# A change to a kernel

A Trainium2 kernel in raw Bass. Each change is traced through the code before it is run; then its result is given, and at the end why.

## The inputs

From the reference program:

~~~python
D_MODEL = 1024
BATCH = 1
SEQ = 256
DEPTH = 1
GLA_HEADS = 4
GLA_DK = 128
GLA_DV = 128
GLA_RANK = 16
GLA_TAU = 16.0
GLA_CHUNK = 16
DIL_PATTERNS = ((128, 1), (512, 4), (2048, 16))
DIL_GROUPS = 3
DIL_HEADS = 4
DIL_DH = 128
DIL_BLOCK = 128
N_GROUPS = 4
EXPERTS_PER_GROUP = 8
N_EXPERTS = N_GROUPS * EXPERTS_PER_GROUP
TOP_K = 2
D_EXPERT = 512
MOE_BLOCK = 128
EPS = 1e-6
GLA_QK_W = GLA_HEADS * GLA_DK
GLA_V_W = GLA_HEADS * GLA_DV
DIL_W = DIL_HEADS * DIL_DH
SPLIT_SIZES = (GLA_QK_W, GLA_QK_W, GLA_V_W, GLA_V_W, GLA_RANK) + (DIL_W,) * (3 * DIL_GROUPS)
IN_COLS = sum(SPLIT_SIZES)
SPLIT_POINTS = tuple(int(v) for v in np.cumsum(SPLIT_SIZES)[:-1])
ALIBI_SLOPES = tuple(2.0 ** (-8.0 * (i + 1) / (DIL_GROUPS * DIL_HEADS)) for i in range(DIL_GROUPS * DIL_HEADS))
DEPTH_2 = 2
HEAD_DIM = 64
A_HEADS = D_MODEL // 256
B_HEADS = D_MODEL // 256
C_HEADS = D_MODEL // 128
A_WIDTH = A_HEADS * HEAD_DIM
B_WIDTH = B_HEADS * HEAD_DIM
C_WIDTH = C_HEADS * HEAD_DIM
def setup_inputs(seed=0):
    out = dict(first_inputs(seed))
    for name, value in second_inputs(seed + 1).items():
        if name != "x":
            out[name + "_2"] = value
    return out
def setup_inputs(seed=0):
    import zlib
    import numpy as np
    out = dict(_drawn_inputs(seed))
    spreads = {}
    factors = {'dil_k_norm_g': 4.219,
     'b_branch_gate': 4.479,
     'b_router_group': 8.0,
     'rw_k_k_2': 4.023,
     'router_b_2': 2.765}
    for name, (base, spread) in spreads.items():
        noise = np.random.default_rng([zlib.crc32(name.encode()), seed]).standard_normal(out[name].shape)
        drawn = base * np.exp(spread * noise) if base else spread * noise
        out[name] = jnp.asarray(drawn.astype(out[name].dtype))
    for name, factor in factors.items():
        out[name] = (out[name] * factor).astype(out[name].dtype)
    return out
~~~

## The kernel

This version passes the check below. Parts that the changes do not touch are left out, as marked.

~~~python
from contextlib import ExitStack
import numpy as np
import concourse.bass as bass
from concourse import mybir
F32 = mybir.dt.float32
I32 = mybir.dt.int32
F32R = mybir.dt.float32r
ALU = mybir.AluOpType
ACT = mybir.ActivationFunctionType
AX = mybir.AxisListType.X
P = 128
S = 256
NT = S // P
# ... lines 14 to 22 left out
N_GROUPS, PER_GROUP = 4, 8
# ... lines 24 to 28 left out
AH, BH, CH, CG = 4, 4, 8, 2
AW, BW, CW = AH * HD, BH * HD, CH * HD
# ... lines 31 to 48 left out
        self.flat, self.at = flat, 0
# ... lines 50 to 63 left out
        self.slot, self.copies, self.ready, self.after = slot, copies, ready, after
# ... lines 65 to 68 left out
def emit(nc, d, out):
    ctx = ExitStack()
    with ctx:
# ... lines 72 to 76 left out
        ps = ctx.enter_context(nc.psum_tensor("ps", [P, 8, 512], F32))
# ... lines 78 to 83 left out
        hT, hT_parts = sb_split("hT", [P, KC, S])
# ... lines 85 to 129 left out
        most = sb("most", [P, 2], I32)
# ... lines 131 to 168 left out
        def sig(name):
            name = step_place[name][0] if name in step_place else name
            if name not in sems:
                sems[name] = sem(name)
            return sems[name]
# ... lines 174 to 189 left out
        def project(name, weight, kc, width, block, engines):
            jobs = []
            rows = weight.rearrange("(p c) n -> p c n", c=kc)
            for c0 in range(0, width, block):
                n = min(block, width - c0)
                s = count["slot"] % SLOTS
                dst = ring[:, s, 0:kc * n].rearrange("p (c n) -> p c n", c=kc)
                u = new_unit([(dst, rows[:, :, c0:c0 + n])])
                u.view = dst
                first = True
                for off in range(0, n, 512):
                    for t in range(NT):
                        e = engines[len(jobs) % len(engines)]
                        count[e] += 1
                        jobs.append(Job(u, first, off, min(512, n - off), t, c0 + off, count["job"], e, count[e]))
                        count["job"] += 1
                        first = False
                slot_free[s] = (proj_done, count["job"])
            jobs_of[name] = jobs
        class Ffn:
            pass
        def weights_of(w1, w3, w2):
            f = Ffn()
            f.w1 = w1.rearrange("e (p c) n -> e p c n", c=KC)
            f.w3 = w3.rearrange("e (p c) n -> e p c n", c=KC)
            f.w2 = w2.rearrange("e (b p c) n -> e b p (c n)", p=P, c=FB // P)
            return f
        def align_slots():
            while count["slot"] % SLOTS:
                count["slot"] += 1
        def plan_dense(w1, w3, w2, nb):
            align_slots()
            f = weights_of(w1, w3, w2)
            f.steps = nb
            f.slots = [k % SLOTS for k in range(nb)]
            f.ready0, f.free0 = list(slot_val), list(slot_free)
            for k in range(nb):
                slot_val[k % SLOTS] += 48
                slot_free[k % SLOTS] = (ffn_used, k + 1)
            return f
        moe_counts = {}
        def plan_moe(name, w1, w3, w2, buckets, per_bucket, nb, gain):
# ... lines 232 to 237 stand in the diff
            f.fills = [f.slots.count(s) for s in range(SLOTS)]
            f.nth = [f.slots[:k + 1].count(s) for k, s in enumerate(f.slots)]
            f.before = dict(moe_counts)
            for n in ("hid", "turned", "hidT", "hidT_upper", "silu", "gu", "used"):
                moe_counts[n] = f.before.get(n, 0) + f.buckets * f.steps
            for n in ("rows", "rows_upper", "sel", "gathered", "places", "sel_turned", "y"):
                moe_counts[n] = f.before.get(n, 0) + f.buckets
            for n in ("upper", "split"):
                moe_counts[n] = f.before.get(n, 0) + 6 * f.buckets * f.steps
            moe_counts["scattered"] = f.before.get("scattered", 0) + 4 * f.buckets
            moe_counts["added"] = f.before.get("added", 0) + 4 * f.buckets + 4
            for s in range(SLOTS):
                moe_counts[f"slot{s}_ready"] = f.before.get(f"slot{s}_ready", 0) + 32 * f.buckets * f.fills[s]
                moe_counts[f"down{s}_ready"] = f.before.get(f"down{s}_ready", 0) + 16 * f.buckets * f.fills[s]
                slot_free[s] = (sig("moe_used"), moe_counts["used"])
            return f
        project("in_a", d["w_in"][0][:, 0:ZA], KC, ZA, 512, ["act"])
        project("in_b", d["w_in"][0][:, ZA:ZA + ZB], KC, ZB, 512, ["act", "dve"])
        project("gates", d["w_branch_gate"][0], KC, 2 * D, 512, ["dve"])
        project("y_gla", d["w_proj_gla"][0], GW // P, D, D, ["dve"])
        project("y_att", d["w_proj_attn"][0], GW // P, D, D, ["dve"])
        project("out_1", d["w_out"][0], KC, D, 512, ["dve"])
        moe1 = plan_moe("moe1", d["w_gate"][0], d["w_up"][0], d["w_down"][0], N_GROUPS, PER_GROUP, NB1, g2T[:])
        n_units_1 = len(units)
        n_units_2, cmp_unit = [0, 0], [None, None]
        n_units_3 = [0, 0]
        for l in range(LAYERS):
            project(f"in_{l}", d["w_in_2"][l], KC, ZW, 512, ["act", "dve"])
            s = count["slot"] % SLOTS
            dst = ring[:, s, 0:2 * 16 * P].rearrange("p (k i h) -> p k i h", k=2, i=16)
            cmp_unit[l] = new_unit([(dst[:, k], d[w][l].rearrange("(i p) h -> p i h", p=P))
                                    for k, w in enumerate(("nsa_kc_w1_2", "nsa_vc_w1_2"))])
            cmp_unit[l].view = dst
            slot_free[s] = (cmp_w_used, l + 1)
            project(f"out_{l}_2", d["w_out_2"][l], KC, D, 512, ["dve"])
            n_units_2[l] = len(units)
            if l == 0:
                ffn = plan_dense(d["ffn_w1_2"], d["ffn_w3_2"], d["ffn_w2_2"], NB2)
            else:
                moe2 = plan_moe("moe2", d["moe_w1_2"][0], d["moe_w3_2"][0], d["moe_w2_2"][0], NE2, 1, NB2,
                                l_gT[:, 3 * l + 1:3 * l + 2, :].rearrange("p a c -> p (a c)"))
# ... lines 279 to 282 left out
        def end_stage(eng, name):
            stage_no[name] += 1
            eng.drain().then_inc(stage_done, 1)
# ... lines 286 to 298 left out
                    sp.wait_ge(*u.after)
                for dst, src in u.copies:
                    sp.dma_start(dst, src).then_inc(slot_ready[u.slot], 16)
        def load_gu(sp, f, slot, e, b, ready):
            gu = ring[:, slot, 0:GU].rearrange("p (c k n) -> p c k n", c=KC, k=2)
            cols = slice(b * FB, b * FB + FB)
            for k, w in enumerate((f.w1, f.w3)):
                w = w[e] if isinstance(e, int) else w[bass.ds(e, 1)].rearrange("a p c n -> (a p) c n")
                sp.dma_start(gu[:, :, k, :], w[:, :, cols]).then_inc(ready, 16)
        def load_down(sp, f, slot, e, b, ready):
            w = f.w2[e] if isinstance(e, int) else f.w2[bass.ds(e, 1)].rearrange("a b p n -> (a b) p n")
            sp.dma_start(ring[:, slot, GU:SLOT], w[b]).then_inc(ready, 16)
        def stream_dense(sp, f):
            for k in range(f.steps):
                slot = k % SLOTS
                if k >= SLOTS:
                    sp.wait_ge(ffn_used, k - SLOTS + 1)
                else:
                    sp.wait_ge(*f.free0[slot])
                load_gu(sp, f, slot, 0, k, slot_ready[slot])
                load_down(sp, f, slot, 0, k, slot_ready[slot])
        def stream_bucket(sp, f, m, g):
            def wait_free(step, k):
                users = [q for q in range(f.steps) if f.slots[q] == f.slots[k]]
                before = [q for q in users if q < k]
                if before:
                    sp.wait_ge(*m.at(step, g * f.steps + before[-1] + 1))
                elif not isinstance(g, int) or g > 0:
                    sp.wait_ge(*m.at(step, g * f.steps - f.steps + users[-1] + 1))
            def down(k):
                wait_free("used", k)
                load_down(sp, f, f.slots[k], g * f.e + k // f.nb, k % f.nb, m(f"down{f.slots[k]}_ready"))
            for k, slot in enumerate(f.slots):
                wait_free("gu", k)
                load_gu(sp, f, slot, g * f.e + k // f.nb, k % f.nb, m(f"slot{slot}_ready"))
                if k:
                    down(k - 1)
            down(f.steps - 1)
        def stream_moe(sp, f):
            for s in range(SLOTS):
                sp.wait_ge(*f.free0[s])
            m = Pass(f, 0)
# ... lines 341 to 347 stand in the diff
                stream_bucket(sp, f, m2, 0)
                with sp.Fori(1, f.buckets) as g:
                    stream_bucket(sp, f, m2, g)
                sp.wait_ge(*m2.at("used", f.buckets * f.steps))
            sp.end_ifs()
            if f is moe1:
                sp.sem_inc(sig("rest_streamed"), 1)
        class Pass:
            def __init__(self, f, turn):
                self.prefix = ("moe", "moe_rest")[turn]
                self.before = {} if turn else f.before
            def __call__(self, name):
                return sig(f"{self.prefix}_{name}")
            def at(self, name, value):
                return self(name), self.before.get(name, 0) + value
        def overfull(eng, f):
            c = 0 if f.name == "moe1" else 1
            return eng.If(eng.value_load(most[0:1, c:c + 1], min_val=0, max_val=S) >= P + 1)
        hT_flat = hT[:].rearrange("p c s -> p (c s)")
        def pe_project(pe, name, xT):
            jobs = jobs_of[name]
            for q, j in enumerate(jobs):
                if j.first:
                    pe.wait_ge(slot_ready[j.unit.slot], j.unit.ready)
                if q >= 4:
                    p = jobs[q - 4]
                    pe.wait_ge(evac_act if p.engine == "act" else evac_dve, p.evac)
                kc = j.unit.view.shape[1]
                for c in range(kc):
                    mm = pe.matmul(ps[:, q % 4, 0:j.n], xT[:, c, j.tile * P:(j.tile + 1) * P],
                                   j.unit.view[:, c, j.off:j.off + j.n], start=(c == 0), stop=(c == kc - 1))
                mm.then_inc(proj_done, 1)
        def evacuate(eng, name, engine, copy):
            for q, j in enumerate(jobs_of[name]):
                if j.engine == engine:
                    eng.wait_ge(proj_done, j.index + 1)
                    copy(j, ps[:, q % 4, 0:j.n]).then_inc(evac_act if engine == "act" else evac_dve, 1)
        nt_xn = arena[:, 0:NT * D].rearrange("p (t n) -> p t n", t=NT)
        nt_sq = arena[:, NT * D:NT * D + D]
        def pe_transpose_x(pe, src, kc, n, ready, value):
            pe.wait_ge(ready, value)
            for c in range(kc):
# ... lines 390 to 527 left out
        MI.at = NT * D + D
# ... lines 529 to 619 left out
        MA.at = b1_at
# ... lines 621 to 723 left out
        def gla_dve(dve):
# ... lines 725 to 751 left out
            for k, (h, t) in enumerate(COMBOS):
# ... lines 753 to 755 left out
                for n in range(NCH):
                    add = ps[:, 2 * (k % 2) + n // 4, (n % 4) * GD:(n % 4 + 1) * GD]
                    last = n == NCH - 1
                    if last and t == NT - 1:
                        dve.drain().then_inc(sig("gla_state"), 1)
                        continue
                    dst = g_st[:, t + 1, 0, :] if last else g_st[:, t, n + 1, :]
                    if last:
                        if k >= 1:
                            dve.wait_ge(*ended("gla_o", k))
                        dve.drain().then_inc(sig("gla_state"), 1)
# ... lines 767 to 773 left out
                dve.drain().then_inc(sig("gla_kv_used"), 1)
# ... lines 775 to 794 left out
        MB.at = b1_at
# ... lines 796 to 913 left out
                vstep(dve, dve.tensor_reduce(t_mx[:, 1:2], t_s1.rearrange("p g n -> p (g n)"), AX, ALU.max))
                if h >= 1:
                    dve.wait_ge(sig("dil_probs"), h)
                dve.tensor_scalar(t_nm, t_mx[:, 0:2], -1.0, None, ALU.mult).then_inc(sig("dil_max"), 1)
                dve.wait_ge(sig("dil_probs"), h + 1)
                vstep(dve, dve.reciprocal(t_rd, t_den))
                dve.wait_ge(sig("dil_pv"), h + 1)
                for t in range(NT):
                    ins = dve.tensor_scalar(t_o[:, t, h * DD:(h + 1) * DD], ps[:, 6, t * DD:(t + 1) * DD], t_rd[:, t:t + 1],
                                            None, ALU.mult)
                ins.then_inc(sig("dil_o"), 1)
            end_stage(dve, "vector")
        def idle_pool(pool):
            end_stage(pool, "gpsimd")
        MC = Arena(arena)
        MC.at = b1_at
        c_bias = MC.take(2 * D)
        c_gate = MC.take(NT, 2 * D)
        c_y = MC.take(NT, D)
        c_t = MC.take(NT, D)
        def gates_copy(dve, j, src):
            return dve.tensor_tensor(c_gate[:, j.tile, j.col:j.col + j.n], src, c_bias[:, j.col:j.col + j.n], ALU.add)
        def y_gla_copy(dve, j, src):
            return dve.tensor_tensor(c_y[:, j.tile, j.col:j.col + j.n], src, c_gate[:, j.tile, j.col:j.col + j.n], ALU.mult)
        def y_att_copy(dve, j, src):
            return dve.tensor_tensor(c_t[:, j.tile, j.col:j.col + j.n], src,
                                     c_gate[:, j.tile, D + j.col:D + j.col + j.n], ALU.mult)
        def residual_copy(dve, j, src):
            cols = x[:, j.tile, j.col:j.col + j.n]
            return dve.tensor_tensor(cols, cols, src, ALU.add)
        MR = Arena(arena)
        MR_AT, MR_SIZE = NT * D + 3600, 320
        MR.at = MR_AT
        r_log = MR.take(NT, 36)
        r_gs, r_oh1, r_oh2, r_em = MR.take(N_GROUPS), MR.take(32), MR.take(32), MR.take(32)
        r_c = MR.take(16)
        r_hit = MR.take(NT, NE2)
        r_place = MR.take(NT, NE2)
        r_count = MR.take(NE2)
        assert MR.at <= MR_AT + MR_SIZE
        def router_pe(pe, w, n, f):
            for t in range(NT):
# ... lines 956 to 962 stand in the diff
                if t:
# ... lines 964 to 981 stand in the diff
            vstep(dve, dve.tensor_tensor(hot, hot, desc[:, 32 - n:32], ALU.mult))
            vstep(dve, dve.tensor_reduce(tie, hot, AX, ALU.max))
            vstep(dve, dve.tensor_scalar(hot, hot, tie, None, ALU.is_equal))
        def top_two(dve, v, n, gate, scale, turn):
            first_max(dve, v, n, r_c[:, 0:1], r_c[:, 1:2], r_oh1[:, 0:n])
            vstep(dve, dve.scalar_tensor_tensor(out=v, in0=r_oh1[:, 0:n], scalar=-4 * BIG, in1=v, op0=ALU.mult, op1=ALU.add))
            first_max(dve, v, n, r_c[:, 2:3], r_c[:, 3:4], r_oh2[:, 0:n])
            dve.tensor_tensor(r_c[:, 4:5], r_c[:, 2:3], r_c[:, 0:1], ALU.subtract).then_inc(sig("router_gap"), 1)
            dve.wait_ge(sig("router_exp"), turn)
            vstep(dve, dve.tensor_scalar(r_c[:, 6:7], r_c[:, 5:6], 1.0, None, ALU.add))
            vstep(dve, dve.reciprocal(r_c[:, 7:8], r_c[:, 6:7]))
            if scale is not None:
                vstep(dve, dve.tensor_tensor(r_c[:, 7:8], r_c[:, 7:8], scale, ALU.mult))
            vstep(dve, dve.tensor_tensor(r_c[:, 8:9], r_c[:, 7:8], r_c[:, 5:6], ALU.mult))
            vstep(dve, dve.tensor_scalar(gate, r_oh1[:, 0:n], r_c[:, 7:8], None, ALU.mult))
            vstep(dve, dve.scalar_tensor_tensor(out=gate, in0=r_oh2[:, 0:n], scalar=r_c[:, 8:9], in1=gate, op0=ALU.mult, op1=ALU.add))
        def router1_act(act):
            for t in range(NT):
                act.wait_ge(sig("router_group"), t + 1)
                act.activation(r_gs, r_log[:, t, 0:N_GROUPS], ACT.Exp, bias=r_c[:, 9:10], accum_out=r_c[:, 10:11])\
                    .then_inc(sig("router_gexp"), 1)
                act.wait_ge(sig("router_gap"), t + 1)
                act.activation(r_c[:, 5:6], r_c[:, 4:5], ACT.Exp).then_inc(sig("router_exp"), 1)
            end_stage(act, "scalar")
        def router1_dve(dve):
            dve.wait_ge(sig("router_logits"), 1)
            for t in range(NT):
                lg = r_log[:, t]
                vstep(dve, dve.tensor_tensor(lg, ps[:, 4 + t, 0:36], r1_b[:], ALU.add))
                hot = r_oh2[:, 0:N_GROUPS]
                first_max(dve, lg[:, 0:N_GROUPS], N_GROUPS, r_c[:, 11:12], r_c[:, 12:13], hot)
                dve.tensor_copy(r_hit[:, t, 0:N_GROUPS], hot)
                dve.tensor_scalar(r_c[:, 9:10], r_c[:, 11:12], -1.0, None, ALU.mult).then_inc(sig("router_group"), 1)
                e8 = lg[:, N_GROUPS:36].rearrange("p (g k) -> p g k", g=N_GROUPS)
                m8 = r_em.rearrange("p (g k) -> p g k", g=N_GROUPS)
                vstep(dve, dve.tensor_tensor(m8, e8, hot.unsqueeze(2).to_broadcast([P, N_GROUPS, PER_GROUP]), ALU.mult))
                vstep(dve, dve.tensor_scalar(hot, hot, BIG, -BIG, ALU.mult, ALU.add))
                vstep(dve, dve.tensor_tensor(m8, m8, hot.unsqueeze(2).to_broadcast([P, N_GROUPS, PER_GROUP]), ALU.add))
                dve.wait_ge(sig("router_gexp"), t + 1)
                vstep(dve, dve.reciprocal(r_c[:, 13:14], r_c[:, 10:11]))
                top_two(dve, r_em, NE1, gate_w[:, t, :], r_c[:, 13:14], t + 1)
            place_dve(dve, moe1)
# ... lines 1024 to 1038 left out
        MF.at = NT * D
# ... lines 1040 to 1047 left out
        MX.at = NT * D + 2 * 2 * FB
        x_hidT, x_hidT_lo = [MX.take(2, FB // P, P) for _ in range(2)]
        MX.at = MR_AT + MR_SIZE
# ... lines 1051 to 1073 left out
        def dense_pe(pe, f):
# ... lines 1075 to 1109 left out
            pe.drain().then_inc(sig("ffn_end"), 1)
# ... lines 1111 to 1343 left out
        def moe_dve_pass(dve, f, m):
            moe_dve_sel(dve, f, m, 0)
            dve.drain().then_inc(m("added"), 4)
# ... lines 1347 to 1361 left out
        def stage_moe_rest(f):
# ... lines 1363 to 1373 left out
            def dve_(dve):
# ... lines 1375 to 1380 left out
                if f is moe1:
# ... lines 1382 to 1425 left out
        MG.at = ml_at
# ... lines 1427 to 1477 left out
        MW.at = ml_at
        HP = BH // 2
# ... lines 1480 to 1483 left out
        w_MT, w_RB, w_RK = [[MW.take(BH, P) for _ in range(NT)] for _ in range(3)]
        w_TT = MW.take(BH, P)
        w_WT = w_lw.rearrange("p t n -> p (t n)").rearrange("p (h n) -> p h n", h=HP)
        w_htmp = w_loT[:, 1, :].rearrange("p (h n) -> p h n", h=HP)
        w_T, w_Lm, w_LTm, w_Yb = [hT_flat[:, k * 512:(k + 1) * 512].rearrange("p (h n) -> p h n", h=BH) for k in range(4)]
        w_L, w_LT = [z[:, k, 0:512].rearrange("p (h n) -> p h n", h=BH) for k in range(2)]
        w_Zb = ycat[:, 0, 512:1024].rearrange("p (h n) -> p h n", h=BH)
# ... lines 1491 to 1497 left out
        LEV = 6
# ... lines 1499 to 1501 left out
        def heads(ap):
            return ap.rearrange("p t (h n) -> p t h n", h=BH)
        def per_head(v):
            return v.rearrange("p (t h) -> p t h", t=NT).unsqueeze(3).to_broadcast([P, NT, BH, HD])
        def rwkv(l):
            def at(name, k, per):
                return ended(name, k, l, per)
            def pe_(pe):
# ... lines 1510 to 1518 left out
                    for t in range(NT):
                        mm = pe.transpose(ps[:, 4, k * S + t * P:k * S + (t + 1) * P], w_lora[:, t, k * P:(k + 1) * P], ident[:])
                mm.then_inc(sig("rw_loT_psum"), 1)
                pe.wait_ge(*at("rw_loT", 1, 1))
                for t in range(NT):
                    tok = slice(t * P, (t + 1) * P)
                    pe.matmul(ps[:, 5, t * BW:(t + 1) * BW], w_loT[0:64, 0, tok], l_lora[0:64, 0, :], start=True, stop=True)
                    pe.matmul(ps[:, 6, t * BW:(t + 1) * BW], w_loT[64:128, 0, tok], l_lora[64:128, 0, :], start=True, stop=True)
                    mm = pe.matmul(ps[:, 7, t * BW:(t + 1) * BW], w_loT[:, 1, tok], l_lora[:, 1, :], start=True, stop=True)
                mm.then_inc(sig("rw_lin"), 1)
                pe.wait_ge(*at("rw_lw", 1, 1))
                for k, m in enumerate((tri_inc, tri_str, same_chunk)):
                    for t in range(NT):
                        pe.matmul(ps[:, k, t * BW:(t + 1) * BW], m[:], w_lw[:, t, :], start=True, stop=True)
                for t in range(NT):
                    for p in range(HP):
                        q = 2 * (t * HP + p)
                        mm = pe.matmul(ps[:, 3, q:q + 2], w_lw[:, t, p * P:(p + 1) * P], half_ind[:], start=True, stop=True)
                mm.then_inc(sig("rw_cum"), 1)
                pe.wait_ge(*at("rw_rkab", 1, 1))
                for q, a in enumerate((w_A, w_R, w_B, w_K)):
                    for p in range(HP):
                        for t in range(NT):
                            mm = pe.transpose(ps[:, q, p * S + t * P:p * S + (t + 1) * P], a[:, t, p * P:(p + 1) * P], ident[:])
                    mm.then_inc(sig("rw_turned"), 1)
                pe.wait_ge(*at("rw_AT", 1, 1))
                pe.wait_ge(*at("rw_BT", 1, 1))
                for t in range(NT):
                    tok = slice(t * P, (t + 1) * P)
                    if t:
                        pe.wait_ge(*at("rw_Uv", t, NT))
                    for s in range(2):
                        half = slice(64 * s, 64 * s + 64)
                        for k, (a, b) in enumerate(((w_BT, w_AT), (w_AT, w_BT), (w_KT, w_AT), (w_BT, w_RT), (w_KT, w_RT))):
                            for p in range(HP):
                                c = (k % 2) * S + p * P
                                mm = pe.matmul(ps[:, 3 * s + k // 2, c:c + P], a[half, p, tok], b[half, p, tok],
                                               start=True, stop=True)
                    mm.then_inc(sig("rw_scores"), 1)
                    for k in range(1, LEV):
                        n = t * (LEV - 1) + k
                        pe.wait_ge(*at("rw_tt", t * LEV + k, NT * LEV))
# ... lines 1561 to 1578 stand in the diff
                        for p in range(HP):
                            h = 2 * p + s
                            pe.matmul(ps[64 * s:64 * s + 64, 0, p * P:(p + 1) * P], w_A[:, t, h * HD:(h + 1) * HD],
                                      w_TT[:, s * HP + p, :], start=True, stop=True)
                            mm = pe.matmul(ps[:, 1, h * HD:(h + 1) * HD], w_MT[t][:, s * HP + p, :], zv[:, t, h * HD:(h + 1) * HD],
                                           start=True, stop=True)
                    mm.then_inc(sig("rw_mv_psum"), 1)
                    pe.wait_ge(*at("rw_mv", t + 1, NT))
                    for s in range(2):
                        for p in range(HP):
                            h = 2 * p + s
                            mm = pe.matmul(ps[:, 2, h * HD:(h + 1) * HD], w_TT[:, s * HP + p, :], w_mv[:, h * HD:(h + 1) * HD],
                                           start=True, stop=True)
                    mm.then_inc(sig("rw_Uv_psum"), 1)
                pe.wait_ge(*at("rw_Uv", NT, NT))
                for t in range(NT):
                    for h in range(BH):
                        i = (h % 2) * HP + h // 2
                        pe.matmul(ps[:, 4 + t, h * HD:(h + 1) * HD], w_RK[t][:, i, :], zv[:, t, h * HD:(h + 1) * HD],
                                  start=(h == 0), stop=False, skip_group_check=True)
                chunks = S // RC
                for n in range(chunks):
                    t, o = n * RC // P, n * RC % P
                    part, tok = slice(o, o + RC), slice(n * RC, (n + 1) * RC)
                    if n:
                        pe.wait_ge(*at("rw_H", n, chunks - 1))
                        for p in range(HP):
                            pe.matmul(ps[part, 3, p * P:(p + 1) * P], w_WT[:, p, tok], w_H[:, p, :], start=True, stop=True)
                        for p in range(HP):
                            mm = pe.matmul(ps[part, 4 + t, p * P:(p + 1) * P], w_RT[:, p, tok], w_H[:, p, :],
                                           start=False, stop=False, skip_group_check=True)
                        mm.then_inc(sig("rw_WH"), 1)
                    pe.wait_ge(*at("rw_U", n + 1, chunks))
                    if n + 1 < chunks:
                        for p in range(HP):
                            cols = slice(p * P, (p + 1) * P)
                            pe.matmul(ps[:, 6, cols], w_Be[part, t, cols], w_U[part, t, cols], start=True, stop=False)
                            mm = pe.matmul(ps[:, 6, cols], w_Ke[part, t, cols], z[part, t, ZB0 + 2 * BW + p * P:ZB0 + 2 * BW + (p + 1) * P],
                                           start=False, stop=True)
                        mm.then_inc(sig("rw_dH"), 1)
                for t in range(NT):
                    for h in range(BH):
                        i = (h % 2) * HP + h // 2
                        mm = pe.matmul(ps[:, 4 + t, h * HD:(h + 1) * HD], w_RB[t][:, i, :], w_U[:, t, h * HD:(h + 1) * HD],
                                       start=False, stop=(h == BH - 1), skip_group_check=True)
                mm.then_inc(sig("rw_Y"), 1)
                end_stage(pe, "tensor")
            def act_(act):
                act.wait_ge(*at("rw_mixed", 1, 1))
                act.activation(w_lora[:, :, 0:64], z[:, :, ZB0 + 768:ZB0 + 832], ACT.Tanh)
                act.copy(w_lora[:, :, 64:128], z[:, :, ZB0 + 832:ZB0 + 896])
                act.activation(w_lora[:, :, 128:256], z[:, :, ZB0 + 896:ZB0 + 1024], ACT.Sigmoid).then_inc(sig("rw_lora"), 1)
                act.wait_ge(*at("rw_logit", 1, 1))
                act.activation(w_lw, w_lw, ACT.Sigmoid).then_inc(sig("rw_sig"), 1)
                act.activation(w_a, w_a, ACT.Sigmoid).then_inc(sig("rw_sig"), 1)
                act.copy(w_g.rearrange("p t n -> p (t n)"), ps[:, 7, :])
                act.wait_ge(*at("rw_kk2", 1, 1))
                act.activation(small[:, 16:24], small[:, 8:16], ACT.Sqrt).then_inc(sig("rw_kkrt"), 1)
                act.wait_ge(*at("rw_cum", 1, 1))
                f = lambda a: a.rearrange("p t n -> p (t n)")
                act.copy(f(w_Ke), ps[:, 2, :])
                act.activation(f(w_R), ps[:, 0, :], ACT.Exp)
                act.activation(f(w_K), ps[:, 0, :], ACT.Exp, scale=-1.0).then_inc(sig("rw_total"), 1)
                act.activation(f(w_A), ps[:, 1, :], ACT.Exp)
                act.activation(w_cend, ps[:, 3, 0:8], ACT.Exp)
                act.wait_ge(*at("rw_toend", 1, 1))
                act.activation(f(w_Ke), f(w_Ke), ACT.Exp).then_inc(sig("rw_exp"), 1)
                act.wait_ge(*at("rw_turned", 2, 4))
                act.copy(w_AT, ps[:, 0, :].rearrange("p (h n) -> p h n", h=HP))
                act.copy(w_RT, ps[:, 1, :].rearrange("p (h n) -> p h n", h=HP)).then_inc(sig("rw_AT"), 1)
                for t in range(NT):
                    act.wait_ge(*at("rw_scores", t + 1, NT))
                    for s in range(2):
                        act.copy(w_LT[:, s * HP:(s + 1) * HP, :], ps[:, 3 * s, 0:S].rearrange("p (h n) -> p h n", h=HP))
# ... lines 1653 to 1659 stand in the diff
                    act.copy(w_mv, ps[:, 1, 0:BW]).then_inc(sig("rw_mv"), 1)
                act.wait_ge(*at("rw_var", 1, 1))
                act.activation(small[:, 24:32], small[:, 16:24], ACT.Sqrt).then_inc(sig("rw_sd"), 1)
                end_stage(act, "scalar")
            def pool_(pool):
                for t in range(NT):
# ... lines 1666 to 1672 stand in the diff
                end_stage(pool, "gpsimd")
            def dve_(dve):
                f = lambda a: a.rearrange("p t n -> p (t n)")
                dve.wait_ge(*at("rw_shift", 1, 1))
                mixt = arena[:, ml_at + 5 * 512:ml_at + 5 * 512 + 1024]
                for t in range(NT):
                    zb_t = z[:, t, ZB0:ZC0]
                    vstep(dve, dve.tensor_tensor(mixt, ps[:, 2 * t:2 * t + 2, :].rearrange("p a b -> p (a b)"), l_mu[:], ALU.mult))
                    ins = dve.tensor_tensor(zb_t, zb_t, mixt, ALU.add)
                    if t + 1 < NT:
                        vstep(dve, ins)
                ins.then_inc(sig("rw_mixed"), 1)
                dve.wait_ge(*at("rw_mixed", 1, 1))
                dve.wait_ge(*at("rw_loT_psum", 1, 1))
                dve.tensor_copy(w_loT.rearrange("p t n -> p (t n)"), ps[:, 4, :]).then_inc(sig("rw_loT"), 1)
                vstep(dve, dve.tensor_tensor(w_kk, zk, row(2), ALU.mult))
                vstep(dve, dve.tensor_tensor(w_B, w_kk, w_kk, ALU.mult))
                vstep(dve, dve.tensor_reduce(w_ss, w_B.rearrange("p t (h n) -> p (t h) n", h=BH), AX, ALU.add))
                dve.tensor_scalar(small[:, 8:16], w_ss, 1e-24, None, ALU.max).then_inc(sig("rw_kk2"), 1)
                dve.wait_ge(*at("rw_lin", 1, 1))
                dve.tensor_tensor(w_lw, ps[:, 5, :].rearrange("p (t n) -> p t n", t=NT), row(0), ALU.add)
                dve.tensor_tensor(w_a, ps[:, 6, :].rearrange("p (t n) -> p t n", t=NT), row(1), ALU.add)\
                    .then_inc(sig("rw_logit"), 1)
                dve.wait_ge(*at("rw_sig", 1, 2))
                dve.tensor_scalar(f(w_lw), f(w_lw), -float(np.exp(-0.5)), None, ALU.mult).then_inc(sig("rw_lw"), 1)
                dve.wait_ge(*at("rw_kkrt", 1, 1))
                vstep(dve, dve.reciprocal(small[:, 0:8], small[:, 16:24]))
                vstep(dve, dve.tensor_tensor(heads(w_kk), heads(w_kk), per_head(small[:, 0:8]), ALU.mult))
                dve.wait_ge(*at("rw_sig", 2, 2))
                vstep(dve, dve.scalar_tensor_tensor(out=w_km, in0=w_a, scalar=-1.0, in1=row(3), op0=ALU.add, op1=ALU.mult))
                vstep(dve, dve.scalar_tensor_tensor(out=w_km, in0=w_km, scalar=1.0, in1=zk, op0=ALU.add, op1=ALU.mult))
                vstep(dve, dve.tensor_tensor(f(w_B), f(w_kk), f(w_a), ALU.mult))
                dve.wait_ge(*at("rw_total", 1, 1))
                dve.tensor_tensor(f(w_Ke), f(w_Ke), ps[:, 0, :], ALU.subtract).then_inc(sig("rw_toend"), 1)
                dve.wait_ge(*at("rw_exp", 1, 1))
                dve.tensor_tensor(w_R, w_R, zr, ALU.mult)
                dve.scalar_tensor_tensor(out=f(w_A), in0=f(w_kk), scalar=-1.0, in1=f(w_A), op0=ALU.mult, op1=ALU.mult)
                vstep(dve, dve.tensor_tensor(f(w_Be), f(w_B), f(w_Ke), ALU.mult))
                dve.tensor_tensor(f(w_Ke), f(w_km), f(w_Ke), ALU.mult)
                vstep(dve, dve.tensor_tensor(f(w_B), f(w_B), f(w_K), ALU.mult))
                dve.tensor_tensor(f(w_K), f(w_K), f(w_km), ALU.mult).then_inc(sig("rw_rkab"), 1)
                dve.wait_ge(*at("rw_turned", 4, 4))
                dve.tensor_copy(w_BT, ps[:, 2, :].rearrange("p (h n) -> p h n", h=HP))
                dve.tensor_copy(w_KT, ps[:, 3, :].rearrange("p (h n) -> p h n", h=HP)).then_inc(sig("rw_BT"), 1)
                for t in range(NT):
                    dve.wait_ge(*at("rw_scores", t + 1, NT))
                    dve.wait_ge(*at("rw_L", t + 1, NT))
# ... lines 1720 to 1727 stand in the diff
                            c = (k % 2) * S
                            ins = dve.tensor_tensor(dst[:, hs, :], ps[:, 3 * s + 1 + k // 2, c:c + S].rearrange("p (h n) -> p h n", h=HP),
                                                    m[:].unsqueeze(1).to_broadcast([P, HP, P]), ALU.mult)
# ... lines 1731 to 1746 stand in the diff
                chunks = S // RC
                for n in range(chunks):
                    t, o = n * RC // P, n * RC % P
                    part = slice(o, o + RC)
                    if n:
                        dve.wait_ge(*at("rw_WH", n, chunks - 1))
                        dve.tensor_tensor(w_U[part, t, :], ps[part, 3, 0:BW], w_Uv[part, t, :], ALU.add).then_inc(sig("rw_U"), 1)
                    else:
                        dve.tensor_copy(w_U[part, t, :], w_Uv[part, t, :]).then_inc(sig("rw_U"), 1)
                    if n + 1 < chunks:
                        dve.wait_ge(*at("rw_dH", n + 1, chunks - 1))
                        dst = w_htmp if n else w_H
                        ins = dve.tensor_tensor(dst, ps[:, 6, 0:HP * P].rearrange("p (h n) -> p h n", h=HP),
                                                same_chunk[:].unsqueeze(1).to_broadcast([P, HP, P]), ALU.mult)
                        if n:
                            vstep(dve, ins)
                            for p in range(HP):
                                q = 2 * (t * HP + p) + n % 2
                                ins = dve.scalar_tensor_tensor(out=w_H[:, p, :], in0=w_H[:, p, :], scalar=w_cend[:, q:q + 1],
                                                               in1=w_htmp[:, p, :], op0=ALU.mult, op1=ALU.add)
                        ins.then_inc(sig("rw_H"), 1)
                dve.wait_ge(*at("rw_Y", 1, 1))
                Y = ps[:, 4:6, 0:BW]
                y8 = w_y.rearrange("p t (h n) -> p (t h) n", h=BH)
                vstep(dve, dve.tensor_copy(w_y, Y))
                vstep(dve, dve.tensor_reduce(small[:, 0:8], y8, AX, ALU.add))
                vstep(dve, dve.tensor_scalar(small[:, 8:16], small[:, 0:8], 1.0 / HD, None, ALU.mult))
                vstep(dve, dve.tensor_tensor(heads(w_y), heads(w_y), per_head(small[:, 8:16]), ALU.subtract))
                vstep(dve, dve.tensor_tensor(f(w_B), f(w_y), f(w_y), ALU.mult))
                vstep(dve, dve.tensor_reduce(small[:, 0:8], w_B.rearrange("p t (h n) -> p (t h) n", h=BH), AX, ALU.add))
                dve.tensor_scalar(small[:, 16:24], small[:, 0:8], 1.0 / HD, GN_EPS, ALU.mult, ALU.add).then_inc(sig("rw_var"), 1)
                vstep(dve, dve.tensor_tensor(w_km, w_km, zr, ALU.mult))
                vstep(dve, dve.tensor_tensor(w_km, w_km, row(4), ALU.mult))
                vstep(dve, dve.tensor_reduce(small[:, 32:40], w_km.rearrange("p t (h n) -> p (t h) n", h=BH), AX, ALU.add))
                vstep(dve, dve.tensor_tensor(heads(w_km), heads(zv), per_head(small[:, 32:40]), ALU.mult))
                dve.wait_ge(*at("rw_sd", 1, 1))
                vstep(dve, dve.reciprocal(small[:, 0:8], small[:, 24:32]))
                vstep(dve, dve.tensor_tensor(heads(w_y), heads(w_y), per_head(small[:, 0:8]), ALU.mult))
                vstep(dve, dve.tensor_tensor(w_y, w_y, row(5), ALU.mult))
                vstep(dve, dve.tensor_tensor(w_y, w_y, row(6), ALU.add))
                vstep(dve, dve.tensor_tensor(f(w_y), f(w_y), f(w_km), ALU.add))
                dve.tensor_tensor(ycat[:, :, AW:AW + BW], w_y, w_g, ALU.mult)
# ... lines 1789 to 1791 left out
        MN.at = ml_at
# ... lines 1793 to 1815 left out
            def at(name, k, per):
                return ended(name, k, l, per)
# ... lines 1818 to 2052 left out
        MP.at = 8192
# ... lines 2054 to 2125 left out
        stages = [
# ... lines 2127 to 2139 left out
            ((lambda pe: router_pe(pe, r1_w, 36, moe1)), router1_act, router1_dve, idle_pool),
            stage_moe(moe1),
            stage_moe_rest(moe1),
# ... lines 2143 to 2174 left out
        def _(sp):
# ... lines 2176 to 2182 left out
            stream_moe(sp, moe1)
# ... lines 2184 to 2227 left out
~~~

## The check

Each version is built for the chip and then run in the instruction-level simulator with its race detector on. The run must end, and the outputs must be finite and agree with the reference within bounds. A version can fail by a data race, a semaphore race, a deadlock, NaN or inf, wrong values, a read of memory that it has not written, or a refusal by the build. The simulator fills memory that was never written with NaN and refuses most reads of bytes that still belong to an earlier tile. The race detector takes semaphore waits and drains, with what follows from them, as order. Queue order serves between TensorE's matmuls and transposes, except in the row-tile case below; on another engine it does not order a compute instruction's write after an earlier compute instruction's read, whatever the distance. It also counts as data races, when nothing orders them, two engines on one PSUM bank and 32-partition quadrant, reads included; two matmuls from different row tiles of one tiling mode into one bank and quadrant; and two Pool instructions in which different Q7 cores both read or both write the same 16 partitions, the cores being counted from each operand's start partition. A wait on an engine's compute instruction covers its earlier compute instructions. Most reads of SBUF or PSUM bytes last written under another tensor's name are refused, padding included.

## Change 1, to the kernel above

~~~diff
--- before.py
+++ after.py
@@ -232,6 +232,7 @@
             align_slots()
             f = weights_of(w1, w3, w2)
             f.name, f.buckets, f.e, f.nb, f.gain = name, buckets, per_bucket, nb, gain
+            f.number = 1 if name == "moe1" else 2
             f.steps = per_bucket * nb
             f.free0 = list(slot_free)
             f.slots = [k % SLOTS for k in range(f.steps)]
@@ -341,7 +342,7 @@
             stream_bucket(sp, f, m, 0)
             with sp.Fori(1, f.buckets) as g:
                 stream_bucket(sp, f, m, g)
-            sp.wait_ge(sig(f"{f.name}_counted"), 1)
+            sp.wait_ge(sig("counted"), f.number)
             with overfull(sp, f):
                 sp.wait_ge(*m.at("used", f.buckets * f.steps))
                 m2 = Pass(f, 1)
@@ -956,7 +957,7 @@
                 for c in range(KC):
                     mm = pe.matmul(ps[:, 4 + t, 0:n], hT[:, c, t * P:(t + 1) * P], w[:, c, :], start=(c == 0), stop=(c == KC - 1))
             mm.then_inc(sig("router_logits"), 1)
-            pe.wait_ge(sig(f"{f.name}_routed"), 1)
+            pe.wait_ge(sig("routed"), f.number)
             nb = f.buckets
             for t in range(NT):
                 pe.matmul(ps[:, 6, t * nb:(t + 1) * nb], causal_up[:], r_hit[:, t, 0:nb], start=True, stop=(t == 0))
@@ -964,18 +965,18 @@
                     pe.matmul(ps[:, 6, t * nb:(t + 1) * nb], ones[:], r_hit[:, t - 1, 0:nb], start=False, stop=True)
             for t in range(NT):
                 mm = pe.matmul(ps[:, 6, NT * nb:(NT + 1) * nb], ones[:], r_hit[:, t, 0:nb], start=(t == 0), stop=(t == NT - 1))
-            mm.then_inc(sig(f"{f.name}_placed"), 1)
+            mm.then_inc(sig("placed"), 1)
             end_stage(pe, "tensor")
         def place_dve(dve, f):
             nb = f.buckets
-            dve.drain().then_inc(sig(f"{f.name}_routed"), 1)
-            dve.wait_ge(sig(f"{f.name}_placed"), 1)
+            dve.drain().then_inc(sig("routed"), 1)
+            dve.wait_ge(sig("placed"), f.number)
             upto = ps[:, 6, 0:NT * nb].rearrange("p (t n) -> p t n", t=NT)
             vstep(dve, dve.tensor_tensor(r_place[:, :, 0:nb], upto, r_hit[:, :, 0:nb], ALU.mult))
             dve.tensor_scalar(r_place[:, :, 0:nb], r_place[:, :, 0:nb], -1.0, None, ALU.add)
             vstep(dve, dve.tensor_reduce(r_count[:, 0:1], ps[:, 6, NT * nb:(NT + 1) * nb], AX, ALU.max))
             c = 0 if f.name == "moe1" else 1
-            dve.tensor_copy(most[:, c:c + 1], r_count[:, 0:1]).then_inc(sig(f"{f.name}_counted"), 1)
+            dve.tensor_copy(most[:, c:c + 1], r_count[:, 0:1]).then_inc(sig("counted"), 1)
         def first_max(dve, v, n, mx, tie, hot):
             vstep(dve, dve.tensor_reduce(mx, v, AX, ALU.max))
             vstep(dve, dve.tensor_scalar(hot, v, mx, None, ALU.is_equal))
@@ -1561,18 +1562,22 @@
                         pe.wait_ge(*at("rw_lm", n, NT * (LEV - 1)))
                         for h in range(BH):
                             mm = pe.matmul(ps[:, 6, h * P:(h + 1) * P], w_Lm[:, h, :], w_TT[:, h, :], start=True, stop=True)
+                        mm.then_inc(sig("rw_y_psum"), 1)
+                        pe.wait_ge(*at("rw_t", t * (LEV - 1) + k, NT * (LEV - 1)))
                         if k + 1 < LEV:
                             for h in range(BH):
                                 mm = pe.matmul(ps[:, 7, h * P:(h + 1) * P], w_LTm[:, h, :], w_T[:, h, :], start=True, stop=True)
-                        mm.then_inc(sig("rw_yz"), 1)
+                            mm.then_inc(sig("rw_z_psum"), 1)
                         pe.wait_ge(*at("rw_y", n, NT * (LEV - 1)))
-                        pe.wait_ge(*at("rw_z", n, NT * (LEV - 1)))
                         for h in range(BH):
                             mm = pe.matmul(ps[:, 6, h * P:(h + 1) * P], w_T[:, h, :], w_Yb[:, h, :], start=True, stop=True)
-                        if k + 1 < LEV:
+                        if k + 1 == LEV:
+                            mm.then_inc(sig("rw_dt"), 1)
+                        else:
+                            pe.wait_ge(*at("rw_z", t * (LEV - 2) + k, NT * (LEV - 2)))
                             for h in range(BH):
                                 mm = pe.matmul(ps[:, 7, h * P:(h + 1) * P], w_TT[:, h, :], w_Zb[:, h, :], start=True, stop=True)
-                        mm.then_inc(sig("rw_dt"), 1)
+                            mm.then_inc(sig("rw_dt"), 1)
                     pe.wait_ge(*at("rw_tt", (t + 1) * LEV, NT * LEV))
                     pe.wait_ge(*at("rw_masked", t + 1, NT))
                     for s in range(2):
@@ -1653,7 +1658,7 @@
                         ins = act.copy(w_L[:, s * HP:(s + 1) * HP, :], ps[:, 3 * s, S:2 * S].rearrange("p (h n) -> p h n", h=HP))
                     ins.then_inc(sig("rw_L"), 1)
                     for k in range(1, LEV):
-                        act.wait_ge(*at("rw_yz", t * (LEV - 1) + k, NT * (LEV - 1)))
+                        act.wait_ge(*at("rw_y_psum", t * (LEV - 1) + k, NT * (LEV - 1)))
                         act.copy(w_Yb, ps[:, 6, :].rearrange("p (h n) -> p h n", h=BH)).then_inc(sig("rw_y"), 1)
                     act.wait_ge(*at("rw_mv_psum", t + 1, NT))
                     act.copy(w_WT[:, :, t * P:(t + 1) * P], ps[:, 0, 0:S].rearrange("p (h n) -> p h n", h=HP))
@@ -1666,7 +1671,8 @@
                     pool.wait_ge(*at("rw_L", t + 1, NT))
                     for k in range(1, LEV):
                         if t or k > 1:
-                            pool.wait_ge(*at("rw_yz", t * (LEV - 1) + k - 1, NT * (LEV - 1)))
+                            pool.wait_ge(*at("rw_y_psum", t * (LEV - 1) + k - 1, NT * (LEV - 1)))
+                            pool.wait_ge(*at("rw_z_psum", t * (LEV - 2) + min(k - 1, LEV - 2), NT * (LEV - 2)))
                         pool.tensor_tensor(w_Lm, w_L, low_b[:, k, :].unsqueeze(1).to_broadcast([P, BH, P]), ALU.mult)
                         pool.tensor_tensor(w_LTm, w_LT, up_b[:, k, :].unsqueeze(1).to_broadcast([P, BH, P]), ALU.mult)\
                             .then_inc(sig("rw_lm"), 1)
@@ -1720,8 +1726,8 @@
                     idn = ident[:].unsqueeze(1).to_broadcast([P, BH, P])
                     dve.tensor_tensor(w_T, w_L, low_b[:, 0, :].unsqueeze(1).to_broadcast([P, BH, P]), ALU.mult)
                     vstep(dve, dve.tensor_tensor(w_TT, w_LT, up_b[:, 0, :].unsqueeze(1).to_broadcast([P, BH, P]), ALU.mult))
-                    dve.tensor_tensor(w_T, w_T, idn, ALU.add)
                     dve.tensor_tensor(w_TT, w_TT, idn, ALU.add).then_inc(sig("rw_tt"), 1)
+                    dve.tensor_tensor(w_T, w_T, idn, ALU.add).then_inc(sig("rw_t"), 1)
                     for s in range(2):
                         hs = slice(s * HP, (s + 1) * HP)
                         for k, (dst, m) in enumerate(((w_MT[t], tri_str), (w_RB[t], tri_inc), (w_RK[t], tri_inc))):
@@ -1731,16 +1737,15 @@
                     ins.then_inc(sig("rw_masked"), 1)
                     for k in range(1, LEV):
                         n = t * (LEV - 1) + k
-                        dve.wait_ge(*at("rw_yz", n, NT * (LEV - 1)))
                         if k + 1 < LEV:
+                            dve.wait_ge(*at("rw_z_psum", t * (LEV - 2) + k, NT * (LEV - 2)))
                             dve.tensor_copy(w_Zb, ps[:, 7, :].rearrange("p (h n) -> p h n", h=BH)).then_inc(sig("rw_z"), 1)
-                        else:
-                            dve.drain().then_inc(sig("rw_z"), 1)
                         dve.wait_ge(*at("rw_dt", n, NT * (LEV - 1)))
-                        if k + 1 < LEV:
-                            dve.tensor_tensor(w_T, w_T, ps[:, 7, :].rearrange("p (h n) -> p h n", h=BH), ALU.add)
                         dve.tensor_tensor(w_TT, w_TT, ps[:, 6, :].rearrange("p (h n) -> p h n", h=BH), ALU.add)\
                             .then_inc(sig("rw_tt"), 1)
+                        if k + 1 < LEV:
+                            dve.tensor_tensor(w_T, w_T, ps[:, 7, :].rearrange("p (h n) -> p h n", h=BH), ALU.add)\
+                                .then_inc(sig("rw_t"), 1)
                     dve.wait_ge(*at("rw_Uv_psum", t + 1, NT))
                     dve.tensor_copy(w_Uv[:, t, :], ps[:, 2, 0:BW]).then_inc(sig("rw_Uv"), 1)
                 dve.wait_ge(*at("rw_Uv", NT, NT))
~~~

### Trace

1. Hunks in order.
   - `plan_moe` sets `f.number` to 1 or 2.
   - `stream_moe`, `router_pe` and `place_dve`: six semaphores `moe1_`/`moe2_` × `counted`, `routed`, `placed` become three, with waits at `f.number`.
   - PE in `rwkv`: `rw_yz` becomes `rw_y_psum` (bank 6) and `rw_z_psum` (bank 7), with a new wait on `rw_t`. The `rw_z` wait moves down to the second bank-7 group.
   - ACT waits on `rw_y_psum`.
   - Pool waits on both new semaphores before rewriting `w_Lm` and `w_LTm`.
   - DVE updates `w_TT` before `w_T`, gives `w_T` its own `rw_t`, and drops the drain that stood in for `rw_z` at the last level.

2. Merged semaphores, values. DVE does `dve.drain().then_inc(sig("routed"), 1)` once for moe1 and once for moe2, giving 1 then 2. PE waits 1 then 2. `placed` is raised by PE to 1 then 2, and DVE waits 1 then 2. `counted` is raised by the copy into `most` to 1 then 2, and SP waits 1 then 2. `plan_moe` sets `number` for both plans, "moe1" and "moe2", so the attribute exists wherever it is read. The numbers match provided each router runs once. The moe1 call is in `stages`; the moe2 call is not printed, but the old waits at 1 imply the same single use.

3. Could a wait for 1 be met by the second increment? For `routed`, DVE's second drain comes after its own `wait_ge(sig("placed"), 1)`, whose increment PE issues after its wait for `routed` 1. For `placed`, DVE must pass its wait for 1 before it raises `routed` to 2, and PE raises `placed` again only after that. For `counted`, the waiter is SP. SP waits inside `stream_moe(sp, moe1)`, and the units planned after moe1 (`in_0` and later) reuse the ring: their slots are freed by `slot_free[s] = (sig("moe_used"), ...)`. If SP streams them after that call, as the planning order has it, the second `counted` needs a projection from weights that SP issues after its wait. Each wait thus precedes the next increment.

4. Does the number of semaphores grow? The RWKV part drops `rw_yz` and adds `rw_y_psum`, `rw_z_psum` and `rw_t`, a net of +2. The router part goes from six to three, a net of −3. The overview in the Trainium skill gives 256 semaphores per core; the count by names falls by one. `step_place` and `ended` are in left-out lines. If the table shares the old names differently the balance could shift, but no printed line shows that.

5. Counts in the RWKV loop, `LEV` = 6, k = 1..5, `NT` = 2.
   - `rw_y_psum`: 5 per t; waits `t*5+k` of 10.
   - `rw_z_psum`: k = 1..4, 4 per t; DVE waits `t*4+k` of 8.
   - `rw_z`: now 4 per t, the drain being gone; PE waits `t*4+k` of 8 only for k < 5.
   - `rw_t`: one at the start and one for each of k = 1..4, 5 per t; PE waits `t*5+k` of 10.
   - `rw_tt`: 1 + 5 = 6 per t, unchanged. `rw_dt`: 5 per t from either branch.

   Every per-layer total equals the `per` argument, so layer 1 starts level.

6. Trip t=0, k=1. PE passes `rw_tt` 1 and `rw_lm` 1 and writes bank 6, making `rw_y_psum` 1. It passes `rw_t` 1, writes bank 7, and makes `rw_z_psum` 1. ACT copies bank 6 to `w_Yb`, giving `rw_y` 1. DVE copies bank 7 to `w_Zb`, giving `rw_z` 1. PE passes `rw_y` 1, writes bank 6 again, passes `rw_z` 1, writes bank 7, and raises `rw_dt` to 1. DVE adds bank 6 to `w_TT` (`rw_tt` 2), then bank 7 to `w_T` (`rw_t` 2). No wait looks ahead of its increment.

7. Bank conflicts on the earlier release. At k=2 PE may write bank 6 on `rw_tt` 2 while DVE still reads bank 7. Is that a conflict? The PSUM page of the Trainium skill makes the hazard one of bank and quadrant, and the banks differ. PE reaches bank 7 only past `rw_t` 2, attached to the DVE read. While ACT reads bank 6, PE writes bank 7. While DVE reads bank 7 for `w_Zb`, PE may write bank 6, but only after ACT's `rw_y`. DVE's mask reads are in banks 1, 2, 4 and 5, which this loop never writes.

8. Last trip, k=5. PE writes bank 6, waits `rw_t` 5 (the update of k=4), skips bank 7, waits `rw_y` 5, and multiplies with the final `w_T`. `rw_dt` 5 follows, DVE updates `w_TT`, and `rw_tt` becomes 6. DVE no longer waits on `rw_yz` at this level; its `rw_dt` 5 wait comes later on PE and implies it. PE then waits `rw_tt` 6 and `rw_masked` 1.

9. Overwrites of SBUF, with the waits checked for each buffer.
   - `w_Lm`, `w_LTm`: Pool at k=2 waits `rw_y_psum` 1 and `rw_z_psum` 1, the two reads of level 1. At k=5 it waits 4 and `min(4,4)` = 4. At t=1, k=1 it waits 5 and 4+0 = 4, the last reads of t=0; level 5's `w_LTm` has no reader. Its own previous writes are ordered through PE's `rw_lm` wait.
   - `w_T`: DVE rewrites it after `rw_dt` n. PE's earlier reads, including the bank-7 group, precede that increment, and PE had waited on `rw_t` for the preceding write.
   - `w_TT`: both reads in a level precede `rw_dt`, including `w_TT` with `w_Zb`.
   - `w_Yb`, `w_Zb`: level k+1's copies wait for PE increments later than PE's reads at level k.

10. Start of a tile on DVE. `w_T` is multiplied without `vstep`, then `w_TT` with `vstep`, then both identity adds. A wait on the `w_TT` multiply covers the earlier `w_T` multiply, so swapping the adds loses no order. At t=1 the first write of `w_T` comes after the `rw_dt` 5 and `rw_Uv_psum` 1 waits, and PE had passed `rw_t` 5. Nothing is left open there.

11. Can Pool's new wait close a cycle? Pool at k waits for PE's groups of k−1. PE's bank-7 group there needs `rw_t` k−1 and `rw_lm` k−1, both already available without Pool's level k. DVE at t=1 needs `rw_L` 2, which ACT raises after finishing t=0. The chain only moves forward.

12. Values. The order of the two adds does not matter: `w_TT` gets bank 6 and `w_T` gets bank 7, neither reading the other. The bank-7 first group still reads the updated `w_T`, and the second group reads `w_TT` before its update.

13. Forecast. No fault follows from the printed lines. The riskiest new access is PE writing bank 7 and reading `w_T` after `rw_tt` no longer covers them; `pe.wait_ge(*at("rw_t", t * (LEV - 1) + k, ...))` closes it. What remains uncertain is the unseen semaphore table and any unseen use of the old names. A pass is expected.

Verdict before the run: it passes the check (chance of passing: 88 in 100).

### Result

The version passed the check.

## Why change 1 passed

A near version failed with a data race:

~~~text
RaceCondition: Single-core race (core 0)
READ(hT) without proper synchronization with prior op WRITE(hT) which is DVE instruction #1024, but this READ is only synchronized with DVE instructions through #1023.
Prior Instruction I-16519 : DVE TensorTensor out=[dt.float32@hT_set:[[2048, 128], [1, 512]]] in=[dt.float32@hT_set:[[2048, 128], [1, 512]], dt.float32@ps_set+3584:[[4096, 128], [1, 512]]] op=AluOpType.add  update:S[rw_t]++1
[cut]
~~~

From that version to this one:

~~~diff
--- before.py
+++ after.py
@@ -1564,6 +1564,6 @@
                             mm = pe.matmul(ps[:, 6, h * P:(h + 1) * P], w_Lm[:, h, :], w_TT[:, h, :], start=True, stop=True)
                         mm.then_inc(sig("rw_y_psum"), 1)
+                        pe.wait_ge(*at("rw_t", t * (LEV - 1) + k, NT * (LEV - 1)))
                         if k + 1 < LEV:
-                            pe.wait_ge(*at("rw_t", t * (LEV - 1) + k, NT * (LEV - 1)))
                             for h in range(BH):
                                 mm = pe.matmul(ps[:, 7, h * P:(h + 1) * P], w_LTm[:, h, :], w_T[:, h, :], start=True, stop=True)
~~~

The place most easily broken is the last level, k = 5, in PE's loop. The change makes DVE add into `w_TT` first, raising `rw_tt`, and only then into `w_T`, raising `rw_t`. So `rw_tt` no longer covers `w_T`. PE reads `w_T` at every level in `w_T[:, h, :], w_Yb[:, h, :]`, including k = 5, where the bank-7 groups are skipped. The line that keeps this right is `pe.wait_ge(*at("rw_t", t * (LEV - 1) + k, ...))`, outside `if k + 1 < LEV`: at t = 0, k = 5 it waits for 5, which the k = 4 add supplies.

The near version had that wait inside the branch, so it was skipped at k = 5. Its message names the write: a DVE add into hT from ps offset 3584 (7 × 512, bank 7), updating `rw_t`, which is the `w_T` add, since `w_T` is the first 512 columns of `hT_flat`. It is instruction #1024, and the read is synchronized only through #1023, likely the `w_TT` add that raises `rw_tt`. The reader is cut; it is likely PE's k = 5 matmul.

The deciding rule comes from the check: only waits and drains, and what follows from them, give order across engines.

On a chip. No chip run of this version is shown, and a pass in the simulator leaves that open.

The trace in hindsight. The forecast was right. Step 8 decided it: at k = 5 PE "waits `rw_t` 5 (the update of k=4)" before using the final `w_T`. Step 9 adds that PE had waited on `rw_t` for the preceding write. Step 13 names the same wait but ties it to bank 7 as well; the near run shows that its placement outside the branch matters for `w_T` at the level without bank 7. 

Step 3's order for `counted` on SP and step 4's view of `step_place` rested on left-out lines, as did step 2's single run of the second router. The pass settles these for the check.

To carry over. When a change splits one completion semaphore into one per buffer, list every read of each buffer in each branch of the loop, the last trip included, and check that the buffer's own wait, or one from which it follows, precedes it there.
